# A change to a kernel

A Trainium2 kernel in Tile. Each change is traced through the code before it is run; then its result is given, and at the end why.

## The inputs

From the reference program:

~~~python
D_MODEL = 1024
BATCH = 1
SEQ = 256
DEPTH = 2
PLE_DIM = 256
D_FF = 2752
M_HEADS = 4
M_HEAD_DIM = 256
M_WIDTH = M_HEADS * M_HEAD_DIM
M_CHUNK = 64
CONV_K = 4
A_Q_HEADS = 16
A_KV_HEADS = 4
A_HEAD_DIM = 64
A_GROUP = A_Q_HEADS // A_KV_HEADS
A_WIDTH = A_Q_HEADS * A_HEAD_DIM
A_KV_WIDTH = A_KV_HEADS * A_HEAD_DIM
WINDOW = 128
A_BLOCK = 128
EPS = 1e-6
N_IN = 4 * M_WIDTH + 2 * M_HEADS + A_WIDTH + 2 * A_KV_WIDTH + 2 * D_MODEL
D_MIX = D_MODEL
A_DIM = D_MIX // 4
A_GROUPS = 4
A_CHUNK = 128
B_HEAD_DIM = 128
B_DIM = D_MIX // 2
B_HEADS = B_DIM // B_HEAD_DIM
B_CONV = 4
B_CHUNK = 64
C_HEAD_DIM = 64
C_DIM = D_MIX - A_DIM - B_DIM
C_HEADS = C_DIM // C_HEAD_DIM
C_CONFIGS = ((128, 1), (512, 4), (2048, 16))
C_QBLOCK = 128
ROPE_THETA = 10000.0
IN_SIZES = (A_DIM, A_DIM, 3 * B_DIM, B_DIM, B_HEADS, B_HEADS, C_DIM, C_DIM, C_DIM)
D_IN = sum(IN_SIZES)
D_FF_2 = ((8 * D_MODEL // 3 + 127) // 128) * 128
N_EXPERTS = 8
TOP_K = 2
N_DENSE = (DEPTH + 1) // 2
def setup_inputs(seed=0):
    out = dict(first_inputs(seed))
    for name, value in second_inputs(seed + 1).items():
        if name != "x":
            out[name + "_2"] = value
    return out
def setup_inputs(seed=0):
    import zlib
    import numpy as np
    out = dict(_drawn_inputs(seed))
    spreads = {}
    factors = {'ffn1_norm': 2.697,
     'm_conv_b': 8.0,
     'm_igate_b': 46.714,
     'm_out_norm': 3.387,
     'a_q_norm': 8.0,
     'a_k_norm': 6.312,
     'a_sinks': 31.293,
     'ple_norm': 4.234,
     'a_ln_g_2': 26.464,
     'a_ln_b_2': 25.271,
     'a_bs_2': 22.019,
     'b_norm_g_2': 7.558}
    for name, (base, spread) in spreads.items():
        noise = np.random.default_rng([zlib.crc32(name.encode()), seed]).standard_normal(out[name].shape)
        drawn = base * np.exp(spread * noise) if base else spread * noise
        out[name] = __import__('jax').numpy.asarray(drawn.astype(out[name].dtype))
    for name, factor in factors.items():
        out[name] = (out[name] * factor).astype(out[name].dtype)
    return out
~~~

## The kernel

This version passes the check below. Parts that the changes do not touch are left out, as marked.

~~~python
from contextlib import ExitStack
import ml_dtypes
import numpy as np
import concourse.bass as bass
import concourse.tile as tile
from concourse import mybir
F32 = mybir.dt.float32
F32R = mybir.dt.float32r
BF16 = mybir.dt.bfloat16
I32 = mybir.dt.int32
AF = mybir.ActivationFunctionType
ALU = mybir.AluOpType
AX = mybir.AxisListType
D = 1024
T = 256
KD = D // 128
DEPTH = 2
FF1 = 2752
FF2 = 2816
EPS = 1e-6
NPIECE = 39
NROW = 6
NRAW = 4
NSPLIT = 6
LAG = 2
MIX1 = "vtvtotot"
def n_tiles(n):
    out, c = [], 0
    while n - c >= 1024 or n - c in (512, 768):
        out.append((c, 512))
        c += 512
    r = n - c
    if r > 512:
        a = (r // 2 + 127) // 128 * 128
        out += [(c, a), (c + a, r - a)]
    elif r:
        out.append((c, r))
    return out
def k_tiles(k):
    return [(c, min(128, k - c)) for c in range(0, k, 128)]
def group(s):
    return 4 if s > 256 else 8
def lay_cols(w, tiles=None):
    k, n = w.shape
    parts = []
    for c, s in tiles or n_tiles(n):
        gr = group(s)
        for g in range(0, k // 128, gr):
            m = min(gr, k // 128 - g)
            b = w[g * 128:(g + m) * 128, c:c + s].reshape(m, 128, s)
            parts.append(b.transpose(1, 0, 2).reshape(-1))
    return np.concatenate(parts)
def lay_rows(w):
    k, n = w.shape
    parts = []
    kt = k_tiles(k)
    for i in range(0, len(kt), 2):
        pair = kt[i:i + 2]
        if len(pair) == 2 and pair[1][1] == 128:
            b = w[pair[0][0]:pair[0][0] + 256].reshape(2, 128, n).transpose(1, 0, 2)
            parts.append(b.reshape(-1))
        else:
            for c, s in pair:
                parts.append(w[c:c + s].reshape(-1))
    return np.concatenate(parts)
class FT:
    def __init__(self, K, name, wide=False):
        self.K, self.name, self.wide, self.p = K, name, wide, {}
    def piece(self, i, b, t):
        key = (i, b // 2) if self.wide else (i, b // 4, t)
        if key not in self.p:
            for j in range(2):
                self.p[(j,) + key[1:]] = self.K.piece([128, 2, T] if self.wide else [128, 4, 128], F32R, self.name)
        return self.p[key]
    def blocks(self, i, b, m, t, w=128):
        p = self.piece(i, b, t)
        if self.wide:
            return p[:w, b % 2:b % 2 + m, t * 128:(t + 1) * 128]
        return p[:w, b % 4:b % 4 + m]
    def per(self):
        return 2 if self.wide else 4
    def stat(self, b, t, w=128):
        return tuple(self.blocks(i, b, 1, t, w).rearrange("p k t -> p (k t)") for i in range(2))
    def mov(self, b):
        return tuple(self.piece(i, b, 0)[:, b % 2] for i in range(2))
class Kernel:
    def __init__(self, tc, A, ctx):
        self.tc, self.nc, self.A = tc, tc.nc, A
        nc = self.nc
        pool = lambda name, bufs=1, **k: ctx.enter_context(tc.tile_pool(name=name, bufs=bufs, **k))
        self.cst = pool("cst")
        self.wp = pool("wp")
        self.sm = pool("sm")
        self.act = pool("act")
        self.pm = pool("pm", space=bass.MemoryType.PSUM)
        self.h = self.cst.tile([128, 2, D], F32, name="h")
        self.clock, self.tasks, self.count, self.depth = 0.0, [], 0, 0
    def spawn(self, gen, delay=0.0):
        self.count += 1
        t = [self.clock + delay, self.count, gen, False]
        self.tasks.append(t)
        return t
    def advance(self, t):
        self.depth += 1
        try:
            t[0] = self.clock + next(t[2])
        except StopIteration:
            t[3] = True
            self.tasks.remove(t)
        self.depth -= 1
    def step(self):
        while True:
            ready = [t for t in self.tasks if t[0] <= self.clock]
            if not ready:
                return
            self.advance(min(ready, key=lambda t: t[1]))
    def join(self, *ts):
        while not all(t[3] for t in ts):
            self.step()
            rest = [t for t in ts if not t[3]]
            if rest:
                self.clock = max(self.clock, min(t[0] for t in self.tasks))
    def mm(self, out, lhsT, rhs, start=True, stop=True):
        n = 1
        for d in out.shape[1:]:
            n *= d
        self.clock += max(n, 256) / 2400.0 if lhsT.dtype == F32R else max(n, 128) / 600.0
        return self.nc.tensor.matmul(out, lhsT, rhs, start=start, stop=stop)
    def tr(self, out, src):
        self.clock += 0.11
        return self.nc.tensor.transpose(out, src, self.ident)
    def load_consts(self):
        nc = self.nc
        self.ident = self.const("c_ident", 128)
        self.mhalf = self.cst.tile([128, 32], F32, name="mhalf")
        nc.vector.memset(self.mhalf, -0.5)
        warm = self.small([128, 1], "warm")
        nc.scalar.activation(warm, self.mhalf[:, 0:1], AF.Tanh)
    def load_consts_1(self):
        nc = self.nc
        self.identb = self.cst.tile([128, 128], BF16, name="identb")
        nc.vector.tensor_copy(self.identb, self.ident)
        self.le = self.const("c_le", 128)
        self.gt = self.const("c_gt", 128)
        self.band = self.const("c_band", 256, BF16)
        self.neg = self.band[:, 128:]
        self.ones = self.cst.tile([128, 128], F32, name="ones")
        nc.vector.memset(self.ones, 1.0)
        self.kz = [self.cst.tile([128, 2, T], F32, name=f"kz{j}") for j in range(4)]
        for p in self.kz:
            for c in range(2):
                nc.gpsimd.memset(p[64 - 64 * c:128 - 64 * c, c], 0.0)
    def load_consts_2(self):
        self.cos = self.const("c_cos", 128).rearrange("p (t d) -> p t d", t=2)
        self.sin = self.const("c_sin", 128).rearrange("p (t d) -> p t d", t=2)
        self.dmask = self.const("c_dmask", 256, BF16)
        self.dnum = self.const("c_dnum", 256, BF16)
        self.lev = self.const("c_lev", 128, BF16)
        self.levT = self.const("c_levT", 7 * 128, BF16).rearrange("p (l s) -> p l s", s=128)
        self.iota = self.const("c_iota", 256)
        self.before = self.const("c_before", 64, BF16).rearrange("p (e j) -> p e j", j=8)
    def const(self, name, n, dt=F32):
        t = self.cst.tile([128, n], dt, name=name)
        self.nc.scalar.dma_start(t, self.A[name])
        return t
    def piece(self, shape, dt=F32, name="pc"):
        return self.act.tile(shape, dt, tag="pc", name=name, bufs=NPIECE)
    def row(self, shape):
        return self.act.tile(shape, F32, tag="row", name="row", bufs=NROW)
    def t1(self, shape, name="t1", dt=F32):
        return self.act.tile(shape, dt, tag="t1", name=name, bufs=6)
    def small(self, shape, tag, bufs=1, dt=F32):
        return self.sm.tile(shape, dt, tag=tag, name=tag, bufs=bufs)
    def ps(self):
        tag = "pw" if self.depth else "ps"
        return self.pm.tile([128, 512], F32, tag=tag, name=tag, bufs=4)
    def bcast_row(self, src, n, tag=None, eng=None):
        out = []
        for c in range(0, n, 512):
            m = min(512, n - c)
            t = self.row([128, m]) if tag is None else self.small([128, m], tag)
            (eng or self.nc.scalar).dma_start(t, bass.AP(tensor=src.tensor, offset=src.offset + c, ap=[[0, 128], [1, m]]))
            out.append(t)
        return out if tag is None else out[0]
    def chunk(self, src, off, p, m, s):
        nc = self.nc
        f = m * s
        raw = self.wp.tile([128, 2048], F32, tag="raw", name="raw", bufs=NRAW)
        nc.sync.dma_start(raw[:p, :f], bass.AP(tensor=src.tensor, offset=src.offset + off, ap=[[f, p], [1, f]]))
        out = []
        step = max(1, 1024 // s)
        for j in range(0, m, step):
            n = min(step, m - j)
            wh = self.wp.tile([128, 1024], F32R, tag="wh", name="wh", bufs=NSPLIT)
            wl = self.wp.tile([128, 1024], F32R, tag="wl", name="wl", bufs=NSPLIT)
            r = raw[:p, j * s:(j + n) * s]
            nc.scalar.activation(wh[:p, :n * s], r, AF.Copy)
            nc.vector.tensor_tensor(wl[:p, :n * s], r, wh[:p, :n * s].bitcast(F32), op=ALU.subtract)
            out += [(wh[:p, i * s:(i + 1) * s], wl[:p, i * s:(i + 1) * s]) for i in range(n)]
        return out
    def chunks_cols(self, src, off, k, tiles):
        for i, (c, s) in enumerate(tiles):
            gr = group(s)
            for g in range(0, k // 128, gr):
                m = min(gr, k // 128 - g)
                w = self.chunk(src, off, 128, m, s)
                off += 128 * m * s
                yield i, [(g + j,) + w[j] for j in range(m)]
    def chunks_rows(self, src, off, k, n):
        kt = k_tiles(k)
        for i in range(0, len(kt), 2):
            pair = kt[i:i + 2]
            if len(pair) == 2 and pair[1][1] == 128:
                w = self.chunk(src, off, 128, 2, n)
                off += 256 * n
                yield [(i + j, 128) + w[j] for j in range(2)]
            else:
                for j, (c, s) in enumerate(pair):
                    w = self.chunk(src, off, s, 1, n)
                    off += s * n
                    yield [(i + j, s) + w[0]]
    def mm3(self, ps, a, b, start, stop):
        self.mm(ps, a[0], b[0], start, False)
        self.mm(ps, a[0], b[1], False, False)
        self.mm(ps, a[1], b[0], False, stop)
    def rstd(self, out, var):
        n = 1
        for s in out.shape[1:]:
            n *= s
        e = self.mhalf[:, :n]
        if len(out.shape) == 3:
            e = e.rearrange("p (a b) -> p a b", b=out.shape[2])
        self.nc.gpsimd.tensor_tensor(out, var, e, op=ALU.pow)
    def split(self, dst, b0, m, t, ps, last=128):
        nc = self.nc
        b = b0
        while b < b0 + m:
            n = min(dst.per() - b % dst.per(), b0 + m - b)
            w = 128
            if last != 128 and b + n == b0 + m:
                if n > 1:
                    n -= 1
                else:
                    w = last
            hi, lo = dst.blocks(0, b, n, t, w), dst.blocks(1, b, n, t, w)
            p3 = ps[:w, (b - b0) * 128:(b - b0 + n) * 128].rearrange("p (k t) -> p k t", t=128)
            nc.scalar.activation(hi, p3, AF.Copy)
            nc.vector.tensor_tensor(lo, p3, hi.bitcast(F32), op=ALU.subtract)
            b += n
    def to_T(self, src, n, dst, b0, t, last=128):
        ps = self.ps()
        for j in range(n):
            w = last if j == n - 1 else 128
            self.tr(ps[:w, j * 128:(j + 1) * 128], src[:, j * 128:j * 128 + w])
        self.split(dst, b0, n, t, ps, last)
    def norm_prep(self, gain, wide=False, eng=None):
        nc = self.nc
        gb = self.bcast_row(gain, D, eng=eng)
        x = FT(self, "x", wide)
        def chain(t):
            ss = self.small([128, 2], "ss", 4)
            junk = self.piece([128, D], BF16, "junk")
            nc.scalar.activation(junk, self.h[:, t], AF.Square, accum_out=ss[:, 0:1])
            nc.vector.tensor_scalar(ss[:, 0:1], ss[:, 0:1], 1.0 / D, EPS, op0=ALU.mult, op1=ALU.add)
            self.rstd(ss[:, 1:2], ss[:, 0:1])
            xn = []
            for c in range(2):
                xn.append(self.piece([128, 512], F32, "xn"))
                nc.vector.scalar_tensor_tensor(xn[c], self.h[:, t, c * 512:(c + 1) * 512], ss[:, 1:2], gb[c], op0=ALU.mult, op1=ALU.mult)
            yield 1.5
            for c in range(2):
                self.to_T(xn[c], 4, x, 4 * c, t)
                yield 0.0
            yield 1.0
        return self.prep(x, chain)
    def raw_prep(self, wide=False):
        x = FT(self, "x", wide)
        def chain(t):
            yield 1.0
            for c in range(2):
                self.to_T(self.h[:, t, c * 512:(c + 1) * 512], 4, x, 4 * c, t)
                yield 0.0
            yield 1.0
        return self.prep(x, chain)
    def prep(self, x, chain):
        x.chain, x.task = chain, {}
        return x
    def go(self, x, t, delay=0.0):
        if x is not None:
            x.task[t] = self.spawn(x.chain(t), delay)
    def need(self, x, *ts):
        for t in ts:
            if t in getattr(x, "task", {}):
                self.join(x.task[t])
    def stream(self, chunks, n, use):
        pend = []
        for i, ch in enumerate(chunks):
            use(0, ch)
            self.step()
            pend.append(ch)
            while len(pend) > (LAG if i < LAG or i >= n - LAG else 1):
                use(1, pend.pop(0))
                self.step()
        for ch in pend:
            use(1, ch)
            self.step()
    def proj(self, x, src, off, k, tiles, evac):
        nk = k // 128
        ps = {}
        def use(t, c):
            i, ch = c
            s = tiles[i][1]
            self.need(x, t)
            if ch[0][0] == 0:
                ps[i, t] = self.ps()
            for kk, wh, wl in ch:
                self.mm3(ps[i, t][:, :s], x.stat(kk, t), (wh, wl), kk == 0, kk == nk - 1)
            if ch[-1][0] == nk - 1:
                evac(i, t, ps.pop((i, t))[:, :s])
        self.stream(self.chunks_cols(src, off, k, tiles), sum((nk + group(s) - 1) // group(s) for c, s in tiles), use)
    def proj_T(self, x, src, off, k, tiles, evac):
        self.need(x, 0, 1)
        for i, ch in self.chunks_cols(src, off, k, tiles):
            ps = self.ps()
            s = tiles[i][1]
            for c in range(0, s, 128):
                w = min(128, s - c)
                for kk, wh, wl in ch:
                    self.mm3(ps[:w, 2 * c:2 * c + T], (wh[:, c:c + w], wl[:, c:c + w]), x.mov(kk), kk == 0, kk == k // 128 - 1)
            evac(i, ps)
            self.step()
    def rows_proj(self, x, src, k, evac):
        nb = (k + 127) // 128
        ps = {}
        def use(t, ch):
            self.need(x, t)
            for kk, p, wh, wl in ch:
                if kk == 0:
                    ps[t] = [self.ps() for n in range(2)]
                if ("blk", kk, t) in getattr(x, "task", {}):
                    self.join(x.task["blk", kk, t])
                for n in range(2):
                    self.mm3(ps[t][n], x.stat(kk, t, p), (wh[:, n * 512:(n + 1) * 512], wl[:, n * 512:(n + 1) * 512]),
                             kk == 0, kk == nb - 1)
            if ch[-1][0] == nb - 1:
                evac(t, ps.pop(t))
        self.stream(self.chunks_rows(src, 0, k, D), (nb + 1) // 2 + (1 if k % 128 else 0), use)
    def ffn(self, x, gate, down, ff, evac_down):
        nc = self.nc
        tiles = n_tiles(ff)
# ... lines 351 to 353 left out
        def chain(g, n, b, t, last):
            yield 1.2
            self.to_T(g, n, hT, b, t, last=last)
            yield 1.0
# ... lines 358 to 374 left out
    def add_h(self, scale, nxt):
        def ev(t, ps):
            for n in range(2):
                hs = self.h[:, t, n * 512:(n + 1) * 512]
                self.nc.vector.scalar_tensor_tensor(hs, ps[n], scale, hs, op0=ALU.mult, op1=ALU.add)
            self.go(nxt, t, 1.0)
        return ev
    def conv_silu2(self, out, ps, w, b):
        nc = self.nc
        y = self.t1([128, T], "cy")
        if b is None:
            nc.scalar.activation(y, ps, AF.Copy, scale=w[:, 3:4])
        else:
            nc.scalar.activation(y, ps, AF.Identity, scale=w[:, 3:4], bias=b)
# ... lines 389 to 409 left out
    def row_scale(self, ss, shape, scale, eps, tag):
        r = self.small(shape, tag, 2)
        self.nc.vector.tensor_scalar(r, ss, scale, eps, op0=ALU.mult, op1=ALU.add)
        o = self.small(shape, tag + "o", 2)
        self.rstd(o, r)
        return o
    def swa(self, za, l, haT):
        nc, A, v = self.nc, self.A, self.nc.vector
# ... lines 418 to 422 left out
        def prep(t):
# ... lines 424 to 446 left out
            for j in range(4):
                for c in range(2):
                    p = slice(64 * c, 64 * c + 64)
                    nc.scalar.activation(kz[j][p, c, t * 128:(t + 1) * 128], ps[p, j * 128:(j + 1) * 128], AF.Copy, scale=gq[p, 1:2])
            for b in range(0, 8, 4):
                ps = self.ps()
# ... lines 453 to 456 left out
                for j in (0, 2):
# ... lines 458 to 460 left out
                    nc.scalar.activation(aqT[g][:, :, t * 128:(t + 1) * 128],
                                         ps[:, j * 128:(j + 2) * 128].rearrange("p (j t) -> p j t", t=128), AF.Copy, scale=gq[:, 0:1])
            yield 4.0
        pT = {}
        def unit(t, kv, u, last):
# ... lines 466 to 480 left out
            v.tensor_scalar(nm, mx, -1.0, None, op0=ALU.mult)
            v.tensor_tensor(es, sinks[:, h0:h0 + nh], mx, op=ALU.subtract)
            for j in range(nh):
                nc.scalar.activation(s[:, j], p3[:, j], AF.Exp, bias=nm[:, j:j + 1], scale=0.125, accum_out=den[:, j:j + 1])
# ... lines 485 to 503 left out
        def lane(i):
            for n, un in enumerate(units):
                if n % 2 == i:
                    yield from unit(*un)
# ... lines 508 to 512 left out
        def whole():
            ts = [self.spawn(prep(t)) for t in range(2)]
            while not all(t[3] for t in ts):
                yield 0.5
            ts = [self.spawn(lane(i), 1.5 * i) for i in range(2)]
            while not all(t[3] for t in ts):
                yield 0.5
        return whole()
    def trans_p(self, s, nh, t, pt, u):
        ps = self.ps()
        for b in range(t + 1):
            for j in range(nh):
                self.tr(ps[:, (b * nh + j) * 128:(b * nh + j + 1) * 128], s[:, j, b * 128:(b + 1) * 128])
        for b in range(t + 1):
            self.nc.scalar.activation(pt[b][:, u:u + nh], ps[:, b * nh * 128:(b + 1) * nh * 128].rearrange("p (j t) -> p j t", t=128), AF.Copy)
    def mlstm_decay(self, za, l, P, m):
        nc, A, v = self.nc, self.A, self.nc.vector
# ... lines 530 to 537 left out
        v.tensor_scalar(x, x, 0.0, None, op0=ALU.min)
        v.tensor_tensor(g[:, :, 4:8], x3, sp.rearrange("p (t h) -> p t h", h=4), op=ALU.subtract)
        G = [self.piece([128, 4, 128], F32, "G") for t in range(2)]
        for t in range(2):
# ... lines 542 to 552 left out
        for t in range(2):
            c = slice(4 * t, 4 * t + 4)
            p = [self.piece([128, 4, 128], F32, "mP") for _ in range(t + 1)]
            P.append(p)
            v.tensor_copy(m[:, 0, c], Fp[:, c])
            d = [self.ps() for _ in range(t + 1)]
# ... lines 559 to 572 left out
    def mlstm(self, qT, kT, vt, P, m, so, t, hmT):
# ... lines 574 to 586 left out
        for b in range(t + 1):
# ... lines 588 to 590 left out
            s = self.piece([128, 4, 128], F32, "sT")
            nc.scalar.activation(s, ps.rearrange("p (h k) -> p h k", k=128), AF.Copy)
            sT.append(s)
        if t:
            v.tensor_tensor(den, den, d2, op=ALU.add)
# ... lines 596 to 600 left out
        for h0 in range(0, 4, 2):
            num = self.ps()
            nums.append(num)
            for j in range(2):
                h = h0 + j
# ... lines 606 to 623 left out
    def hybrid_mix(self, l, x, nxt):
        nc, A = self.nc, self.A
        w = A["w_in"][l]
        off = 0
        P2 = lambda n: [[self.piece([128, 512], F32, n) for _ in range(2)] for _ in range(2)]
        tiles = [(0, 392), (392, 384), (776, 384), (1160, 384)]
# ... lines 630 to 632 left out
        def ev(i, t, ps):
            za[t][i] = self.piece([128, tiles[i][1]], F32, "za")
            nc.scalar.activation(za[t][i], ps, AF.Copy)
        self.proj(x, w, off, D, tiles, ev)
        off += D * 1544
# ... lines 638 to 647 left out
        def ev_qk(c, ps):
            qk[c // 2] = self.piece([128, 2, T], F32, "qk")
            for j in range(2):
                self.conv_silu2(qk[c // 2][:, j], ps[:, j * T:(j + 1) * T], cw[:, c + j], cw[:, c + j, 4:5])
        def ev_v(i, t, ps):
            vt[t][i] = self.piece([128, 512], F32, "vt")
            nc.scalar.activation(vt[t][i], ps, AF.Copy)
        def ev_o(i, t, ps):
            o = tho[t][i] = self.piece([128, 512], F32, "tho")
            nc.scalar.activation(o, ps, AF.Tanh, scale=0.5)
            nc.vector.scalar_tensor_tensor(o, o, 1.0, gn[i], op0=ALU.add, op1=ALU.mult)
# ... lines 659 to 671 left out
        def ev(i, t, ps):
            gates[t][i] = self.piece([128, 512], F32, "gate")
            nc.scalar.activation(gates[t][i], ps, AF.Tanh, scale=0.5)
        self.proj(x, w, off, D, t512 * 2, ev)
        self.join(swa)
        def ev(i, t, ps):
            o = gates[t][i]
            nc.vector.scalar_tensor_tensor(o, o, 1.0, ps, op0=ALU.add, op1=ALU.mult)
# ... lines 680 to 682 left out
        def chain(o, i, t):
            yield 1.5
            self.to_T(o, 4, mT, 4 * i, t)
            yield 1.0
        def ev(i, t, ps):
            o, u = gates[t][i], gates[t][2 + i]
            nc.vector.scalar_tensor_tensor(u, u, 1.0, ps, op0=ALU.add, op1=ALU.mult)
            nc.vector.tensor_tensor(o, o, u, op=ALU.add)
            task = self.spawn(chain(o, i, t))
            for j in range(4):
                mT.task["blk", 4 * i + j, t] = task
# ... lines 694 to 696 left out
    def ple(self, l, x, nxt):
        nc, A = self.nc, self.A
# ... lines 699 to 701 left out
        hi, lo = pT.piece(0, 0, 0), pT.piece(1, 0, 0)
        nc.scalar.activation(hi, pr, AF.Copy)
        nc.vector.tensor_tensor(lo, pr, hi.bitcast(F32), op=ALU.subtract)
        pp = [[None] * 2 for _ in range(2)]
        def ev(i, t, ps):
            pp[t][i] = self.piece([128, 512], F32, "pp")
            nc.scalar.activation(pp[t][i], ps, AF.Copy)
        self.proj(pT, A["ple_proj_w"][l], 0, 256, [(0, 512), (512, 512)], ev)
        def ev(t, ps):
            for n in range(2):
                h = self.h[:, t, n * 512:(n + 1) * 512]
                th = self.piece([128, 512], F32, "th")
                nc.scalar.activation(th, ps[n], AF.Tanh, scale=0.5)
                nc.vector.scalar_tensor_tensor(th, th, 1.0, pp[t][n], op0=ALU.add, op1=ALU.mult)
                nc.vector.scalar_tensor_tensor(h, th, 0.5, h, op0=ALU.mult, op1=ALU.add)
            self.go(nxt, t, 2.5)
# ... lines 718 to 746 left out
    def dilated(self, zc, yT, y0):
# ... lines 748 to 751 left out
        for t in range(2):
            parts = [(zc[t][0][:, 8:264], 0), (zc[t][0][:, 264:388], 256), (zc[t][1][:, :132], 380)]
            z = self.piece([128, 8, 64], F32, "rz")
            zf = z.rearrange("p h d -> p (h d)")
            zs.append(zf)
            for p, c in parts:
                nc.scalar.activation(zf[:, c:c + p.shape[-1]], p, AF.Copy)
            r = self.piece([128, 8, 64], F32, "rp")
            for c in range(2):
# ... lines 761 to 765 left out
        for t in range(2):
# ... lines 767 to 770 left out
            p3 = ps.rearrange("p (j t) -> p j t", t=128)
            nc.scalar.activation(qT[:, :, t * 128:(t + 1) * 128], p3[:, :2], AF.Copy)
            for j in range(2):
                for c in range(2):
                    p = slice(64 * c, 64 * c + 64)
                    nc.scalar.activation(kz[j][p, c, t * 128:(t + 1) * 128], p3[p, 2 + j], AF.Copy)
            yield 1.5
        def unit(t, u, pt):
# ... lines 779 to 800 left out
        def out(t, pt):
            o = self.ps()
            for j in range(2):
                for c in range(2):
                    h = 2 * j + c
                    for b in range(t + 1):
                        self.mm(o[64 * c:64 * c + 64, j * 128:(j + 1) * 128],
                                zc[b][1][:, 132 + 64 * h:132 + 64 * (h + 1)], pt[b][:, h], b == 0, b == t)
            self.split(yT, y0, 2, t, o)
        def one(t):
            pt = [self.piece([128, 4, 128], F32, "cpT") for _ in range(t + 1)]
            ts = [self.spawn(unit(t, u, pt), 1.0 * u) for u in range(0, 4, 4 // (t + 1))]
            while not all(x[3] for x in ts):
                yield 0.3
            out(t, pt)
            yield 1.0
        yield from one(0)
        yield from one(1)
    def delta_gates(self, zc, l, be, E):
        nc, A, v = self.nc, self.A, self.nc.vector
# ... lines 821 to 827 left out
        v.tensor_scalar(be, be, 0.5, 0.5, op0=ALU.mult, op1=ALU.add)
# ... lines 829 to 832 left out
        G = [self.piece([128, 4, 128], F32, "dG") for _ in range(2)]
# ... lines 834 to 852 left out
    def delta(self, kqv, be, E, gates, ys):
# ... lines 854 to 861 left out
        def scales(i, o):
            sqs = []
            for g in range(2):
                sqs.append(self.piece([128, 2, T], F32, "dsq"))
                nc.scalar.activation(sqs[-1], kqv[2 * i + g], AF.Square)
            yield 2.0
# ... lines 868 to 876 left out
        v.tensor_tensor(bk, be, kap, op=ALU.mult)
# ... lines 878 to 883 left out
        def m_part(t, b):
            e = E[t] if b == t else E[2]
            ps = self.ps()
            for h in range(4):
                mm(hs(ps, h), k(h, t), k(h, b))
            M = Ms[t, b] = pc("dM")
            for h in range(4):
                v.scalar_tensor_tensor(M[:, h], hs(ps, h), row[:, t, h:h + 1], e[:, h], op0=ALU.mult, op1=ALU.mult)
        def inverse(t):
            b4 = lambda a: a[:, None, :].to_broadcast([128, 4, 128])
            M = Ms[t, t]
# ... lines 895 to 898 left out
            v.tensor_tensor(r, blk(ps), b4(self.levT[:, 0]), op=ALU.mult)
            v.tensor_tensor(r, b4(self.ident), r, op=ALU.subtract)
            yield 1.6
            for l in range(1, 7):
# ... lines 903 to 910 left out
                for h in range(4):
                    mm(hs(ps, h), tT[:, h], y[:, h])
                v.tensor_tensor(r, r, blk(ps), op=ALU.subtract)
                yield 0.9
        def a_part():
# ... lines 916 to 943 left out
        for t, b in order:
            m_part(t, b)
            yield 0.0
            if b == t:
                ts.append(self.spawn(inverse(t), 2.0))
        ts.append(self.spawn(a_part(), 1.0))
        while not all(t[3] for t in ts):
            yield 0.3
        w = []
        for t in range(2):
            vb = As["v", t]
            if t:
                ps = self.ps()
                for h in range(4):
                    mm(hs(ps, h), As["m"][:, h], w[0][:, h])
                v.tensor_tensor(vb, vb, blk(ps), op=ALU.subtract)
                yield 1.0
            ps = self.ps()
            for h in range(4):
                mm(hs(ps, h), R[t][:, h], vb[:, h])
            wt = pc("dw")
            nc.scalar.activation(wt, blk(ps), AF.Copy)
            w.append(wt)
            yield 0.8
            def out(t):
# ... lines 969 to 985 left out
    def trans4(self, a, o):
        ps = self.ps()
        for h in range(4):
            self.tr(ps[:, h * 128:(h + 1) * 128], a[:, h])
        self.nc.scalar.activation(o, ps.rearrange("p (h s) -> p h s", s=128), AF.Copy)
        return o
    def add_ln(self, g, b, nxt, out=None):
        nc, v = self.nc, self.nc.vector
        alpha = (2.0 * DEPTH) ** 0.25
        gb, bb = self.bcast_row(g, D), self.bcast_row(b, D)
        def ev(t, ps, sums=None):
            h = self.h[:, t]
            st = self.small([128, 6], "lst", 2)
            if sums is None:
                sums = st[:, 0:2]
                for n in range(2):
                    c = slice(n * 512, (n + 1) * 512)
                    v.scalar_tensor_tensor(h[:, c], h[:, c], alpha, ps[n], op0=ALU.mult, op1=ALU.add, accum_out=sums[:, n:n + 1])
            v.tensor_tensor(st[:, 2:3], sums[:, 0:1], sums[:, 1:2], op=ALU.add)
            v.tensor_scalar(st[:, 2:3], st[:, 2:3], -1.0 / D, None, op0=ALU.mult)
            junk = self.piece([128, D], BF16, "junk")
            nc.scalar.activation(junk, h, AF.Square, bias=st[:, 2:3], accum_out=st[:, 3:4])
            v.tensor_scalar(st[:, 4:5], st[:, 3:4], 1.0 / D, 1e-5, op0=ALU.mult, op1=ALU.add)
            self.rstd(st[:, 5:6], st[:, 4:5])
            for n in range(2):
                c = slice(n * 512, (n + 1) * 512)
                v.scalar_tensor_tensor(h[:, c], h[:, c], st[:, 2:3], gb[n], op0=ALU.add, op1=ALU.mult)
            for n in range(2):
                c = slice(n * 512, (n + 1) * 512)
                v.scalar_tensor_tensor(h[:, c], h[:, c], st[:, 5:6], bb[n], op0=ALU.mult, op1=ALU.add)
                if out is not None:
                    nc.sync.dma_start(out[:, t, c], h[:, c])
            self.go(nxt, t, 1.0)
        return ev
    def mix2(self, l, x, nxt):
        nc, A, v = self.nc, self.A, self.nc.vector
        w = A["w_in_2"][l]
        off = 0
        cw = self.small([128, 12, 4], "cw2")
        nc.scalar.dma_start(cw, A["conv_2"][l])
        zc = [[None] * 2 for _ in range(2)]
        def ev(i, t, ps):
            zc[t][i] = self.piece([128, 388], F32, "zc")
            nc.scalar.activation(zc[t][i], ps, AF.Copy)
        self.proj(x, w, off, D, [(0, 388), (388, 388)], ev)
        off += D * 776
        be, E, yT = self.small([128, 2, 4], "dbe"), [None] * 3, FT(self, "yT")
        gates = self.spawn(self.delta_gates(zc, l, be, E), 0.5)
        dil = self.spawn(self.dilated(zc, yT, 0), 1.0)
        kqv = {}
        def ev_T(c, ps):
            kqv[c // 2] = self.piece([128, 2, T], F32, "kqv")
            for j in range(2):
                self.conv_silu2(kqv[c // 2][:, j], ps[:, j * T:(j + 1) * T], cw[:, c + j], None)
            if c % 4 == 2:
                kqv["kqv"[c // 4]] = True
        def part(i):
            self.proj_T(x, w, off, D, [(0, 256), (256, 256)], lambda c, ps: ev_T(4 * i + 2 * c, ps))
        ys = [None, None]
        part(0)
        off += D * 512
        delta = self.spawn(self.delta(kqv, be, E, gates, ys), 2.0)
        K = {"ln_g": self.bcast_row(A["a_ln_g_2"][l], 256, "alg"), "ln_b": self.bcast_row(A["a_ln_b_2"][l], 256, "alb")}
        K["ws"] = self.row([128, 4, 128])
        nc.scalar.dma_start(K["ws"], A["a_ws_2"][l])
        nc.gpsimd.tensor_tensor(K["ws"], K["ws"], self.le[:, None, :].to_broadcast([128, 4, 128]), op=ALU.mult)
        K["bs"] = self.small([128, 4], "abs")
        nc.scalar.dma_start(K["bs"], A["a_bs_2"][l])
        gm = []
        def ev(i, t, ps):
            gm.append(self.spawn(self.gmlp(ps, t, K, yT, 2)))
        self.proj(x, w, off, D, [(0, 512)], ev)
        off += D * 512
        part(1)
        off += D * 512
        ng = self.bcast_row(A["b_norm_g_2"][l], 128, "dng")
        v.tensor_scalar(ng, ng, 0.5, None, op0=ALU.mult)
        zs = [None, None]
        def ev(i, t, ps):
            z = zs[t] = self.piece([128, 512], F32, "zs")
            z3 = z.rearrange("p (h d) -> p h d", d=128)
            nc.scalar.activation(z, ps, AF.Tanh, scale=0.5)
            v.scalar_tensor_tensor(z, z, 1.0, ps, op0=ALU.add, op1=ALU.mult)
            v.tensor_tensor(z3, z3, ng[:, None, :].to_broadcast([128, 4, 128]), op=ALU.mult)
        self.proj(x, w, off, D, [(0, 512)], ev)
        off += D * 512
        part(2)
        yT.task = {}
        def fin(t):
            while ys[t] is None:
                yield 0.3
            z3 = zs[t].rearrange("p (h d) -> p h d", d=128)
            yield 3.0
            v.tensor_tensor(z3, z3, ys[t], op=ALU.mult)
            yield 0.8
            self.to_T(zs[t], 4, yT, 4, t)
            yield 1.0
        fs = [self.spawn(fin(t)) for t in range(2)]
        for t in range(2):
            for b in range(8):
                yT.task["blk", b, t] = [dil, dil, gm[t], gm[t]][b] if b < 4 else fs[t]
        self.rows_proj(yT, A["w_out_2"][l], D, self.add_ln(A["ln1_g_2"][l], A["ln1_b_2"][l], nxt))
    def moe(self, x):
        nc, A, v = self.nc, self.A, self.nc.vector
        rw = self.t1([128, KD, 8], "rw")
        nc.scalar.dma_start(rw, A["moe_router_2"])
        rh = [self.t1([128, KD, 8], n, F32R) for n in ("rh", "rl")]
        v.tensor_copy(rh[0], rw)
        v.tensor_tensor(rh[1], rw, rh[0].bitcast(F32), op=ALU.subtract)
        rt = self.small([128, 3, 2, 8], "rt")
        sel, pos, cmb = [rt[:, i] for i in range(3)]
        over = self.small([128, 1], "rover", dt=I32)
        xt = [[[None] * 2 for t in range(2)] for i in range(2)]
        def tokens(t):
            while not x.task[t][3]:
                yield 0.5
            for c in range(2):
                for i in range(2):
                    xt[i][t][c] = self.piece([128, 512], F32R, "xt")
                h = self.h[:, t, c * 512:(c + 1) * 512]
                nc.scalar.activation(xt[0][t][c], h, AF.Copy)
                v.tensor_tensor(xt[1][t][c], h, xt[0][t][c].bitcast(F32), op=ALU.subtract)
                nc.scalar.activation(h, h, AF.Copy, scale=(2.0 * DEPTH) ** 0.25)
        def router():
            while not (x.task[0][3] and x.task[1][3]):
                yield 0.5
            ps = self.ps()
            for k in range(KD):
                self.mm3(ps[:8, :T], (rh[0][:, k], rh[1][:, k]), x.mov(k), k == 0, k == KD - 1)
            lT = self.t1([8, T], "lT")
            nc.scalar.activation(lT, ps[:8, :T], AF.Copy)
            yield 0.5
            ps = self.ps()
            for t in range(2):
                nc.tensor.transpose(ps[:, 8 * t:8 * t + 8], lT[:, t * 128:(t + 1) * 128], self.ident[:8, :8])
            yield 0.5
            self.route(ps[:, :16].rearrange("p (t e) -> p t e", e=8), sel, cmb)
            yield 2.5
            ps = self.ps()
            mm = self.mm
            mm(ps[:, 0:8], self.le, sel[:, 0])
            mm(ps[:, 8:16], self.ones, sel[:, 0], True, False)
            mm(ps[:, 8:16], self.le, sel[:, 1], False, True)
            mm(ps[:, 16:24], self.ones, sel[:, 0], True, False)
            mm(ps[:, 16:24], self.ones, sel[:, 1], False, True)
            v.tensor_tensor(pos, ps[:, 0:16].rearrange("p (t e) -> p t e", e=8), sel, op=ALU.mult)
            v.tensor_scalar(pos, pos, -1.0, None, op0=ALU.add)
            top = self.small([128, 2], "rtop")
            v.tensor_reduce(top[:, 0:1], ps[:, 16:24], AX.X, ALU.max)
            v.tensor_scalar(top[:, 0:1], top[:, 0:1], -128.0, 0.0, op0=ALU.add, op1=ALU.max)
            v.tensor_copy(over, top[:, 0:1])
            yield 1.0
        routed = self.spawn(router())
        for t in range(2):
            self.spawn(tokens(t))
        g = [None] * 2
        def ev(i, t, ps):
            if i == 0:
                g[t] = self.piece([128, 512], F32, "ga")
                nc.scalar.activation(g[t], ps, AF.Silu)
            else:
                v.tensor_tensor(g[t], g[t], ps, op=ALU.mult)
        self.proj(x, A["moe_gu_2"], 0, D, n_tiles(FF2)[:1] * 2, ev)
        self.join(routed)
        sums = self.small([128, 2, 2], "sums")
        self.experts(xt, pos, cmb, 0, sums, g)
        n = nc.values_load(over[0:1, 0:1], min_val=0, max_val=128)
        with self.tc.If(n > 0):
            self.experts(xt, pos, cmb, 128, sums)
        return sums
    def route(self, ps, sel, cmb):
        nc, v = self.nc, self.nc.vector
        lg = self.small([128, 2, 8], "lg")
        c = self.small([128, 2, 2, 8, 8], "rc")
        st = self.small([128, 4], "rst")
        full = [128, 2, 8, 8]
        v.tensor_copy(lg, ps)
        this, other = lg[:, :, :, None].to_broadcast(full), lg[:, :, None, :].to_broadcast(full)
        v.tensor_reduce(st[:, 0:2], lg, AX.X, ALU.max)
        v.tensor_scalar(st[:, 0:2], st[:, 0:2], -1.0, None, op0=ALU.mult)
        v.tensor_tensor(c[:, 0], other, this, op=ALU.is_gt)
        v.tensor_tensor(c[:, 1], other, this, op=ALU.is_equal)
        for t in range(2):
            nc.scalar.activation(lg[:, t], lg[:, t], AF.Exp, bias=st[:, t:t + 1])
        v.tensor_tensor(c[:, 1], c[:, 1], self.before[:, None].to_broadcast(full), op=ALU.mult)
        v.tensor_tensor(c[:, 0], c[:, 0], c[:, 1], op=ALU.add)
        v.tensor_reduce(sel, c[:, 0], AX.X, ALU.add)
        v.tensor_scalar(sel, sel, 1.5, None, op0=ALU.is_lt)
        v.tensor_tensor(cmb, lg, sel, op=ALU.mult)
        v.tensor_reduce(st[:, 2:4], cmb, AX.X, ALU.add)
        v.reciprocal(st[:, 2:4], st[:, 2:4])
        v.tensor_tensor(cmb, cmb, st[:, 2:4, None].to_broadcast([128, 2, 8]), op=ALU.mult)
    def gather(self, xt, pos, cmb, e0, first, out, g=None):
# ... lines 1179 to 1181 left out
        for t in range(2):
            for j in range(2):
                v.tensor_scalar(s[:, t, j], self.iota[:, first:first + 128], pos[:, t, e0 + j:e0 + j + 1], None, op0=ALU.is_equal)
        nc.scalar.activation(sr, s, AF.Copy)
        yield 1.5
        if g:
# ... lines 1188 to 1192 left out
            p3 = ps.rearrange("p (b s) -> p b s", s=128)
            nc.scalar.activation(hh[0], p3, AF.Copy)
            v.tensor_tensor(hh[1], p3, hh[0].bitcast(F32), op=ALU.subtract)
            out.append(hh)
        xe = FT(self, "xe", wide=True)
        for k in range(0, KD, 2):
            for i in range(2):
                ps = self.ps()
                for kk in range(2):
                    f = (k + kk) * 128
                    for t in range(2):
                        self.mm(ps[:, kk * T:(kk + 1) * T], xt[i][t][f // 512][:, f % 512:f % 512 + 128],
                                sr[:, t].rearrange("p j s -> p (j s)"), t == 0, t == 1)
                nc.scalar.activation(xe.piece(i, k, 0), ps.rearrange("p (k s) -> p k s", k=2), AF.Copy)
            yield 0.0 if g else 3.0
        ps = self.ps()
# ... lines 1209 to 1211 left out
        sT = self.piece([128, 2, 2, 128], F32R, "ST")
        nc.scalar.activation(sT, ps.rearrange("p (j t s) -> p j t s", j=2, t=2), AF.Copy)
        ps = self.ps()
        cm = self.small([128, 2], "cm", 2)
# ... lines 1216 to 1221 left out
    def experts(self, xt, pos, cmb, first, sums, g=None):
        nc, A, v = self.nc, self.A, self.nc.vector
        tiles = n_tiles(FF2)
# ... lines 1225 to 1228 left out
        def back(e, down, sT, cm):
            j = e % 2
            yh = []
            for c in range(2):
                yh.append([self.piece([128, 512], F32R, "yh") for _ in range(2)])
                nc.scalar.activation(yh[c][0], down[c], AF.Copy, scale=cm[:, j:j + 1])
                v.scalar_tensor_tensor(yh[c][1], down[c], cm[:, j:j + 1], yh[c][0].bitcast(F32), op0=ALU.mult, op1=ALU.subtract)
            yield 2.0
            for t in range(2):
# ... lines 1238 to 1247 left out
        def turn(g, nb, hh):
            yield 1.2
            ps = self.ps()
            for b in range(nb):
                self.tr(ps[:, b * 128:(b + 1) * 128], g[:, b * 128:(b + 1) * 128])
            hh += [self.piece([128, 4, 128], F32R, "hh") for _ in range(2)]
            p3 = ps[:, :nb * 128].rearrange("p (b s) -> p b s", s=128)
            nc.scalar.activation(hh[0][:, :nb], p3, AF.Copy)
            v.tensor_tensor(hh[1][:, :nb], p3, hh[0][:, :nb].bitcast(F32), op=ALU.subtract)
            yield 1.0
        def up(x, n, j, gen):
            s = tiles[n][1]
            g = self.piece([128, 512], F32, "ga")
            for m in range(2):
                ps = self.ps()
                for _ in range(KD // group(s)):
                    i, ch = next(gen)
                    for kk, wh, wl in ch:
                        self.mm3(ps[:, :s], x.stat(kk, j), (wh, wl), kk == 0, kk == KD - 1)
                    self.step()
                if m == 0:
# ... lines 1269 to 1273 left out
        def dn(n, hT, task, down, gen):
            for _ in range(tiles[n][1] // 256):
                for kk, p, wh, wl in next(gen):
                    self.join(task)
                    if kk == 0:
                        down.extend(self.ps() for _ in range(2))
                    b = kk - tiles[n][0] // 128
                    for c in range(2):
                        self.mm3(down[c], (hT[0][:, b], hT[1][:, b]), (wh[:, c * 512:(c + 1) * 512], wl[:, c * 512:(c + 1) * 512]),
                                 kk == 0, kk == FF2 // 128 - 1)
                self.step()
        prev, last = None, None
        for e in range(8):
# ... lines 1287 to 1291 left out
            n0 = 1 if g and e == 0 else 0
            gen_gu = self.chunks_cols(A["moe_gu_2"], e * size_gu + n0 * 2 * D * tiles[0][1], D, [x for x in tiles[n0:] for _ in range(2)])
            gen_dn = self.chunks_rows(A["moe_dn_2"], e * size_dn, FF2, D)
            for n in range(nt):
# ... lines 1296 to 1307 left out
    def run(self, x, out):
        nc, A = self.nc, self.A
        rows = lambda a: a.rearrange("(t p) d -> p t d", p=128)
        nc.sync.dma_start(self.h[:, 0], rows(x)[:, 0])
        self.load_consts()
        y = self.norm_prep(A["ffn1_norm"][0], eng=nc.sync)
        self.go(y, 0)
        self.need(y, 0)
        def second(x):
            nc.sync.dma_start(self.h[:, 1], rows(x)[:, 1])
            self.load_consts_1()
            yield from y.chain(1)
        y.task[1] = self.spawn(second(x), 1.0)
        x = y
        for l in range(DEPTH):
            nxt = self.norm_prep(A["mix_norm"][l], wide=True)
            self.ffn(x, A["ffn1_gu"][l], A["ffn1_dn"][l], FF1, self.add_h(0.5, nxt))
# ... lines 1325 to 1329 left out
            self.ffn(x, A["ffn2_gu"][l], A["ffn2_dn"][l], FF1, self.add_h(0.5, nxt))
            x, nxt = nxt, self.norm_prep(A["ffn1_norm"][l + 1]) if l + 1 < DEPTH else self.raw_prep(wide=True)
            self.ple(l, x, nxt)
            x = nxt
        for l in range(DEPTH):
            nxt = self.raw_prep(wide=l % 2 == 1)
            self.mix2(l, x, nxt)
# ... lines 1337 to 1347 left out
NEG = -1.0e30
def consts():
# ... lines 1350 to 1355 left out
    for l in range(7):
        b = 1 << l
        lev.append((i[:, None] // (2 * b) == i[None, :] // (2 * b)) & (i[:, None] // b % 2 == 1) & (i[None, :] // b % 2 == 0))
    lev = [m.astype(np.float32) for m in lev]
    off = 128 + i[:, None] - np.arange(256)[None, :]
# ... lines 1361 to 1366 left out
    return {
# ... lines 1368 to 1373 left out
        "c_iota": np.tile(np.arange(256, dtype=np.float32), (128, 1)),
        "c_before": half(np.tile((np.arange(8)[None, :] < np.arange(8)[:, None]).astype(np.float32).reshape(-1), (128, 1))),
# ... lines 1376 to 1418 left out
def lay_pairs(a, b, tiles):
    return np.concatenate([lay_cols(m, [t]) for t in tiles for m in (a, b)])
def lay_moe(I):
    return {
        "moe_router_2": I["moe_router_2"][0].reshape(KD, 128, 8).transpose(1, 0, 2).copy(),
        "moe_gu_2": np.concatenate([lay_pairs(a, b, n_tiles(FF2)) for a, b in zip(I["moe_w_gate_2"][0], I["moe_w_up_2"][0])]),
        "moe_dn_2": np.concatenate([lay_rows(w) for w in I["moe_w_down_2"][0]]),
    }
def layout(I):
    I = {k: np.asarray(v) for k, v in I.items()}
# ... lines 1429 to 1442 left out
def kernel(**inputs):
# ... lines 1444 to 1446 left out
    arrays, A = {}, {}
    for name, a in layout(inputs).items():
        name_d = f"in_{name}_dram"
        arrays[name_d] = np.ascontiguousarray(a)
        A[name] = nc.dram_tensor(name_d, a.shape, mybir.dt.from_np(a.dtype), kind="ExternalInput").ap()
    out = nc.dram_tensor("out_0_dram", (T, D), F32, kind="ExternalOutput").ap()
    with tile.TileContext(nc) as tc, ExitStack() as ctx:
        Kernel(tc, A, ctx).run(A["x"], out)
    r = run_bass_kernel_spmd(nc, [arrays], core_ids=[0])
    return r.results[0]["out_0_dram"].reshape(1, T, D)
~~~

## The check

Each version is built for the chip and then run in the instruction-level simulator with its race detector on. The run must end, and the outputs must be finite and agree with the reference within bounds. A version can fail by a data race, a semaphore race, a deadlock, NaN or inf, wrong values, a read of memory that it has not written, or a refusal by the build. The simulator fills memory that was never written with NaN and refuses most reads of bytes that still belong to an earlier tile. Tile gives a tile its slot at its first write; tiles of one tag take their slots in the order in which the code first writes them, while other ready work may be reordered; a deadlock over slots is found when the kernel is built. The race detector takes semaphore waits and drains, with what follows from them, as order. Queue order serves between TensorE's matmuls and transposes, except in the row-tile case below; on another engine it does not order a compute instruction's write after an earlier compute instruction's read, whatever the distance. It also counts as data races, when nothing orders them, two engines on one PSUM bank and 32-partition quadrant, reads included; two matmuls from different row tiles of one tiling mode into one bank and quadrant; and two Pool instructions in which different Q7 cores both read or both write the same 16 partitions, the cores being counted from each operand's start partition. A wait on an engine's compute instruction covers its earlier compute instructions. Most reads of SBUF or PSUM bytes last written under another tensor's name are refused, padding included.

## Change 1, to the kernel above

~~~diff
--- before.py
+++ after.py
@@ -23,6 +23,7 @@
 NRAW = 4
 NSPLIT = 6
 LAG = 2
+NEARLY = 3
 MIX1 = "vtvtotot"
 def n_tiles(n):
     out, c = [], 0
@@ -95,6 +96,7 @@
         self.pm = pool("pm", space=bass.MemoryType.PSUM)
         self.h = self.cst.tile([128, 2, D], F32, name="h")
         self.clock, self.tasks, self.count, self.depth = 0.0, [], 0, 0
+        self.early = {}
     def spawn(self, gen, delay=0.0):
         self.count += 1
         t = [self.clock + delay, self.count, gen, False]
@@ -185,9 +187,20 @@
     def chunk(self, src, off, p, m, s):
         nc = self.nc
         f = m * s
+        out = []
+        early = self.early.pop((src.tensor.name, src.offset + off), [])
+        for i, q in enumerate(early):
+            if i % 2 == 0:
+                wh = self.wp.tile([128, 1024], F32R, tag="wh", name="wh", bufs=NSPLIT)
+                wl = self.wp.tile([128, 1024], F32R, tag="wl", name="wl", bufs=NSPLIT)
+            w = wh[:, i % 2 * 512:i % 2 * 512 + 512], wl[:, i % 2 * 512:i % 2 * 512 + 512]
+            nc.scalar.activation(w[0], q, AF.Copy)
+            nc.vector.tensor_tensor(w[1], q, w[0].bitcast(F32), op=ALU.subtract)
+            out.append(w)
+        if out:
+            return out
         raw = self.wp.tile([128, 2048], F32, tag="raw", name="raw", bufs=NRAW)
         nc.sync.dma_start(raw[:p, :f], bass.AP(tensor=src.tensor, offset=src.offset + off, ap=[[f, p], [1, f]]))
-        out = []
         step = max(1, 1024 // s)
         for j in range(0, m, step):
             n = min(step, m - j)
@@ -198,6 +211,11 @@
             nc.vector.tensor_tensor(wl[:p, :n * s], r, wh[:p, :n * s].bitcast(F32), op=ALU.subtract)
             out += [(wh[:p, i * s:(i + 1) * s], wl[:p, i * s:(i + 1) * s]) for i in range(n)]
         return out
+    def ahead(self, src, off):
+        q = self.early[src.tensor.name, src.offset + off] = []
+        for j in range(4):
+            q.append(self.piece([128, 512], F32, "early"))
+            self.nc.sync.dma_start(q[j], bass.AP(tensor=src.tensor, offset=src.offset + off + j * 512, ap=[[2048, 128], [1, 512]]))
     def chunks_cols(self, src, off, k, tiles):
         for i, (c, s) in enumerate(tiles):
             gr = group(s)
@@ -1087,6 +1105,8 @@
         self.rows_proj(yT, A["w_out_2"][l], D, self.add_ln(A["ln1_g_2"][l], A["ln1_b_2"][l], nxt))
     def moe(self, x):
         nc, A, v = self.nc, self.A, self.nc.vector
+        for i in range(NEARLY):
+            self.ahead(A["moe_gu_2"], i * 512 * 512)
         rw = self.t1([128, KD, 8], "rw")
         nc.scalar.dma_start(rw, A["moe_router_2"])
         rh = [self.t1([128, KD, 8], n, F32R) for n in ("rh", "rl")]
~~~

### Trace

1. The diff, hunk by hunk.
   - `NEARLY = 3`: a constant.
   - `self.early = {}` in `__init__`: a Python dict.
   - `chunk`: pops a list under `(src.tensor.name, src.offset + off)`. If the list is not empty, it fills `wh`/`wl` tiles (tags "wh", "wl") from those tiles and returns before `raw` is made. `out = []` moves up.
   - `ahead`: four tiles of tag "pc", [128, 512] F32, each filled by a DMA from the sync queue.
   - `moe`: calls `ahead` three times, before `rw`.

2. Do the keys match what `chunk` later asks for? The consumer is `self.proj(x, A["moe_gu_2"], 0, D, n_tiles(FF2)[:1] * 2, ev)`. With FF2 = 2816 the first tile is (0, 512), so the list is (0, 512) twice. `group(512)` is 4 and `k // 128` is 8, giving two chunks per tile and four in all. Each advances `off` by 128 * 4 * 512 = 262144. `ahead` uses `i * 512 * 512` = 0, 262144, 524288, which are chunks 0, 1, 2. Chunk 3 at 786432 has no key and takes the raw route. All three entries are popped inside this `proj`.

3. Could another caller pop an entry? Only `moe_gu_2` keys exist. Experts 0 starts at `n0 * 2 * D * tiles[0][1]` = 1048576 when `g` is given, past all three keys, and the entries are gone by then. Other tensors have other names, as `in_{name}_dram` differs per input. For them the default `[]` leaves `out` empty, and the code continues as before.

4. Do the bytes match? The old load puts `[[f, p], [1, f]]` with f = 2048 in `raw`, and block i is `raw[:, i*512:(i+1)*512]`. The new load for j has offset `off + j * 512` and pattern `[[2048, 128], [1, 512]]`, so partition p, column c is off + 2048p + 512j + c, the same element. The last element read by chunk 2 is 524288 + 127*2048 + 1536 + 511 = 786431, inside the tensor. Values agree.

5. The fill of `wh`/`wl`. At i = 0 a pair is made and columns 0:512 are written; at i = 1, `i % 2 * 512` parses as (1)*512 and columns 512:1024 are written; i = 2 makes the second pair; i = 3 fills it. The result is four (wh, wl) entries in order j = 0..3, zipped by `(g + j,) + w[j]`. Two pairs per chunk is also what the old loop took (step = 1024 // 512 = 2, m = 4), so NSPLIT = 6 sees the same demand. `mm3` reads only written columns.

6. Operand legality. `nc.scalar.activation(w[0], q, AF.Copy)` reads F32 SBUF and writes F32R SBUF. The vector subtract has two SBUF inputs, both starting at partition 0, so the different-quadrant hazard which the Trainium skill describes for VectorE does not arise. The result rounds as before: hi from Copy, lo as the difference.

7. Who writes `q` before the read? The DMA covers all [128, 512] of each tile, under the name of that tile, and Tile orders ScalarE's read and VectorE's read after its completion. The subtract reads `w[0]`, written by the Copy just before it, a dependency Tile also sees. Both readers hold the slot until they finish, so a later "pc" tile cannot overwrite it. No PSUM is touched.

8. Can 12 early tiles starve tag "pc", with 39 slots? Slots go in order of first writes. At the `moe` call, `rows_proj` of `mix2` has emitted its last matmuls and `evac`, so yT, zs and junk have all their readers earlier in code, and their slots come free without help from later instructions. The joins on "blk" tasks in `rows_proj` finish `dil`, `gm` and `fs` before that. What may still run are the chains of `x`.

9. Counting live tiles with real numbers:
   - Early: 3 * 4 = 12.
   - `x` is wide here if the call is for l = 1 (`raw_prep(wide=l % 2 == 1)`; the router's `x.mov` and `stat` also demand a wide layout). Keys are b // 2 = 0..3 for two halves: 8 tiles of [128, 2, 256]. Total 20.
   - `tokens`: 2 halves * 2 t * 2 c = 8. Total 28.
   
   Chunk 0's generator pulls its four early tiles into `wh` before `need(x, 0)` is reached, so those four already have their last reader emitted: 24 needed from then on. `ga` for t = 0 arrives after chunk 1, when 8 early tiles are finished, and `ga` for t = 1 later still: at most 4 + 8 + 8 + 2 = 22. All are under 39, and even the sum 12 + 8 + 8 + 2 = 30 is.

10. Could the early tiles wait on "wh"/"wl" slots held up by something later? Chunk 0 uses two pairs, chunk 1 two, chunk 2 two: six in all. `stream` keeps at most LAG = 2 chunks pending at the end of a trip, and with the next chunk just drawn that is three, six pairs, as before. Chunk 2's pairs may wait for the last readers of earlier pairs, whose matmuls are emitted already. Chunk 3 needs pairs 7 and 8, and chunk 0's second use was emitted during trip i = 2 when pend reached 3. That closes without a cycle.

11. Queue blocking on sync: the 12 DMAs wait for slots of earlier "pc" tiles, and no earlier-coded instruction waits for anything behind them on that queue. The raw load of chunk 3 follows them and waits for nothing that a blocked early DMA would prevent, since for their slots those need only mix2's finished readers.

12. Does `experts` start with extra pressure? By then all three lists are popped and read, so its live set is the old one, inside and outside `tc.If(n > 0)`. Its left-out lines receive no new tile. Space: no new tag, and [128, 512] F32 is 2 KiB, the size "pc" already has.

13. Neighbours: `rw` uses the scalar queue, and its tag "t1" is untouched. `self.early` is set before any `chunk` call.

14. Forecast: nothing found fails. The riskiest new access is the 12-tile hold on "pc" across the x chains and `tokens`; the count of 28 against 39, with `chunk` reading four before each use, closes it. A pass is expected; left-out lines of `run` hold the small remaining risk.

Verdict before the run: it passes the check (chance of passing: 91 in 100).

### Result

The version passed the check.

## Why change 1 passed

A near version deadlocked:

~~~text
DeadlockException: Deadlock detected!
Tile raw_17124 (needed by I-17125, InstDMACopy from kernel.py::199) is waiting for a slot of tag 'raw' (without tag= or offset=, a tile's tag is its name) of pool 'wp' (bufs=4); all of that tag's slots are held by raw_16888, raw_17056, raw_17078, raw_17102.
Tile wh_16748 (needed by I-16750, InstActivation from kernel.py::193) is waiting for a slot of tag 'wh' (without tag= or offset=, a tile's tag is its name) of pool 'wp' (bufs=6); all of that tag's slots are held by wh_16701, wh_16705, wh_16709, wh_16713, wh_16740, wh_16744.
If the tiles on a line above must be live at the same time, raise bufs= for their tag or give some of them another tag.
[cut]
~~~

From that version to this one:

~~~diff
--- before.py
+++ after.py
@@ -24,4 +24,5 @@
 NSPLIT = 6
 LAG = 2
+NEARLY = 3
 MIX1 = "vtvtotot"
 def n_tiles(n):
@@ -188,10 +189,13 @@
         f = m * s
         out = []
-        for q in self.early.pop((src.tensor.name, src.offset + off), []):
-            wh = self.wp.tile([128, 1024], F32R, tag="wh", name="wh", bufs=NSPLIT)[:, :512]
-            wl = self.wp.tile([128, 1024], F32R, tag="wl", name="wl", bufs=NSPLIT)[:, :512]
-            nc.scalar.activation(wh, q, AF.Copy)
-            nc.vector.tensor_tensor(wl, q, wh.bitcast(F32), op=ALU.subtract)
-            out += [(wh, wl)]
+        early = self.early.pop((src.tensor.name, src.offset + off), [])
+        for i, q in enumerate(early):
+            if i % 2 == 0:
+                wh = self.wp.tile([128, 1024], F32R, tag="wh", name="wh", bufs=NSPLIT)
+                wl = self.wp.tile([128, 1024], F32R, tag="wl", name="wl", bufs=NSPLIT)
+            w = wh[:, i % 2 * 512:i % 2 * 512 + 512], wl[:, i % 2 * 512:i % 2 * 512 + 512]
+            nc.scalar.activation(w[0], q, AF.Copy)
+            nc.vector.tensor_tensor(w[1], q, w[0].bitcast(F32), op=ALU.subtract)
+            out.append(w)
         if out:
             return out
@@ -1099,10 +1103,9 @@
             for b in range(8):
                 yT.task["blk", b, t] = [dil, dil, gm[t], gm[t]][b] if b < 4 else fs[t]
-        if l == DEPTH - 1:
-            for i in range(3):
-                self.ahead(A["moe_gu_2"], i * 262144)
         self.rows_proj(yT, A["w_out_2"][l], D, self.add_ln(A["ln1_g_2"][l], A["ln1_b_2"][l], nxt))
     def moe(self, x):
         nc, A, v = self.nc, self.A, self.nc.vector
+        for i in range(NEARLY):
+            self.ahead(A["moe_gu_2"], i * 512 * 512)
         rw = self.t1([128, KD, 8], "rw")
         nc.scalar.dma_start(rw, A["moe_router_2"])
~~~

The tightest place is the "wh" and "wl" tags, with `NSPLIT = 6`. In this `proj`, `n` is 4 and `LAG` is 2. `stream` therefore calls `use(1, pend.pop(0))` for chunk 0 only on the trip that has already drawn chunk 2, so three chunks hold their pairs together. `if i % 2 == 0:` makes one pair per two early tiles: 3 × 2 = 6, exactly the six slots. Chunk 3 is drawn after chunk 0's last use has been emitted.

The near version made a half-used pair for each early tile, four per chunk. The message shows the result. `wh_16748` waits while six tiles hold "wh". By their numbering these are likely chunk 0's four and chunk 1's first two. The slot it needs comes free after chunk 0's second use, whose "ps" tile the code first writes behind the "ps" tile of chunk 2's first use; tiles of one tag keep that order, and chunk 2's first pair comes behind `wh_16748`. The wait on `raw_17124` is likely a consequence.

That all six slots were held is seen in the message; that a slot returns only after its tile's last access, here a read, is how Tile frees slots, and the count comes from the code. The message as printed, which is cut, names no "pc" tile, so it does not blame the early tiles themselves. The near version's build gave no program. What this version does on a chip is not run.

The trace in hindsight. The forecast was right. Step 10 decided it: three chunks live, "six pairs, as before", and chunk 0's second use emitted "during trip i = 2 when pend reached 3". With step 5's two pairs per chunk this recounts to 6 of 6 slots, the very limit that the near version broke. One remark in step 9 is false: `stat` also serves the narrow layout, through the last line of `blocks`, and the router does not call it; only `x.mov` needs the wide layout. The count does not rest on that remark. Step 14 called the 12-tile hold on "pc" the riskiest access; its count, 28 and at most 30 against 39, holds, but "wh" and "wl" had no slack at all. Steps 9 and 12 rest partly on left-out lines of `run` and `experts`. The pass settles the slot doubts of steps 8 to 11 for the build.

To carry over. When a change alters how many pool tiles one weight chunk takes, multiply that by the chunks that the streaming loop holds before the first one's last use, and compare the product with the tag's `bufs`.
